# A change to a kernel

A Trainium2 kernel in raw Bass. Each change is traced through the code before it is run; then its result is given, and at the end why.

## The inputs

From the reference program:

~~~python
D_MODEL = 1024
BATCH = 1
SEQ = 512
DEPTH = 2
GRID_W = 64
CTX_LEN = 256
HEAD_DIM = 64
ROPE_THETA = 10000.0
Q_BLOCK = 128
RMS_EPS = 1e-6
H_A = 8
NOPE_A = 64
ROPE_A = 32
V_A = 64
Q_LORA = 384
KV_LORA = 256
H_B = 8
KV_B = 2
G_B = H_B // KV_B
AB_IN = Q_LORA + KV_LORA + ROPE_A + H_B * HEAD_DIM + 2 * KV_B * HEAD_DIM
AB_OUT = H_A * V_A + H_B * HEAD_DIM
H_C = 16
WIN_R = 8
WIN_C = 16
C_WIDTH = H_C * HEAD_DIM
N_GROUPS = 4
EXPERTS_PER_GROUP = 8
N_EXPERTS = N_GROUPS * EXPERTS_PER_GROUP
TOP_K = 2
D_EXPERT = 512
MOE_BLOCK = 128
N_EVEN = (DEPTH + 1) // 2
N_ODD = DEPTH // 2
RET_HEADS = 4
RET_HEAD_DIM = 128
RET_CHUNK = 128
DSA_HEADS = 8
DSA_HEAD_DIM = 64
DSA_PATTERNS = ((128, 1), (512, 4), (2048, 16))
DSA_BLOCK = 128
T5_BUCKETS = 32
T5_MAX_DIST = 2048
MLSTM_HEADS = 4
MLSTM_HEAD_DIM = 256
MLSTM_CHUNK = 128
MLSTM_CONV = 4
D_FF = 2816
FFN_CONV = 3
LN_EPS = 1e-5
DEEPNORM_ALPHA = (2.0 * DEPTH) ** 0.25
DEEPNORM_BETA = (8.0 * DEPTH) ** -0.25
N_ODD_2 = DEPTH // 2
def setup_inputs(seed=0):
    out = dict(first_inputs(seed))
    for name, value in second_inputs(seed + 1).items():
        if name != "x":
            out[name + "_2"] = value
    return out
def setup_inputs(seed=0):
    import zlib
    import numpy as np
    out = dict(_drawn_inputs(seed))
    spreads = {}
    factors = {'norm_mix': 2.919,
     'mla_q_norm': 5.634,
     'mla_kv_norm': 3.095,
     'gqa_q_norm': 6.619,
     'gqa_k_norm': 6.248,
     'na_rpb': 8.0,
     'moe_b_rg': 8.0,
     'moe_b_re': 4.073,
     'rel_bias_2': 6.45,
     'odd_conv_w_2': 5.348,
     'ffn_conv_b_2': 8.0}
    for name, (base, spread) in spreads.items():
        noise = np.random.default_rng([zlib.crc32(name.encode()), seed]).standard_normal(out[name].shape)
        drawn = base * np.exp(spread * noise) if base else spread * noise
        out[name] = __import__('jax').numpy.asarray(drawn.astype(out[name].dtype))
    for name, factor in factors.items():
        out[name] = (out[name] * factor).astype(out[name].dtype)
    return out
~~~

## The kernel

This version passes the check below. Parts that the changes do not touch are left out, as marked.

~~~python
import math
from contextlib import ExitStack
import numpy as np
import concourse.bass as bass
from concourse import mybir
F32 = mybir.dt.float32
F32R = mybir.dt.float32r
I32 = mybir.dt.int32
ACT = mybir.ActivationFunctionType
ALU = mybir.AluOpType
AX = mybir.AxisListType
PART = 128
BANK = 512
D = 1024
DC = D // PART
CTX, SEQ = 256, 512
TOK = CTX + SEQ
CTX_T, SEQ_T, TOK_T = CTX // PART, SEQ // PART, TOK // PART
LAT = slice(CTX, TOK)
DEPTH = 2
GRID_W = 64
# ... lines 22 to 24 left out
H_B, KV_B, HEAD = 8, 2, 64
# ... lines 26 to 34 left out
SLOTS, SMALL = 64, 32
RET_H, RET_D = 4, 128
# ... lines 37 to 40 left out
D_FF, FFN_CONV = 2816, 3
FC = D_FF // PART
# ... lines 43 to 46 left out
QUADS, PAIR = PART // QUAD, 2 * QUAD
# ... lines 48 to 59 left out
    at = {}
    for b, entries in enumerate(PARAM_BLOCKS):
        r = 0
        for name, rows in entries:
# ... lines 64 to 112 left out
    half, slot = np.divmod(np.arange(PART, dtype=np.float32)[:, None], np.float32(SLOTS))
# ... lines 114 to 120 left out
    col = np.arange(GRID_W)
# ... lines 122 to 126 left out
    half = RET_D // 2
# ... lines 128 to 145 left out
    def __init__(self, n, src, dst, gain, bias, size, by_column=False):
        self.n, self.src, self.dst, self.gain, self.bias, self.inv_n, self.by_column = n, src, dst, gain, bias, 1.0 / size, by_column
class Ahead:
    def __init__(self, P, pieces, into=None):
        if into is None:
            P.ahead_loads += len(pieces)
        self.pieces, self.into = pieces, P.ahead_in if into is None else into
        self.arrived = 16 * (P.ahead_loads if into is None else len(pieces))
    def start(self, sp):
        for slot, source in self.pieces:
            sp.dma_start(slot, source).then_inc(self.into, 16)
    def wait(self, eng):
        eng.wait_ge(self.into, self.arrived)
class FirstSlab:
    PARTS = 2
    def __init__(self, nc, P, first, tiles, sem):
        self.nc, self.P, self.first = nc, P, first
        self.hi, self.lo = tiles
        self.rounded, self.split = sem("first_rounded"), sem("first_split")
        self.made = False
    def pool(self, pool):
        raw = raw_slab(self.P, 0)
# ... lines 168 to 175 left out
    def wait(self, eng):
        eng.wait_ge(self.split, self.PARTS)
# ... lines 178 to 180 left out
    def __init__(self, eng, sem):
        self.eng, self.sem, self.n = eng, sem, 0
# ... lines 183 to 186 left out
def scope(nc, ctx, tag):
    sems = []
    def release():
        for s in sems:
            nc.gpsimd.sem_clear(s)
            nc.release_semaphore(s)
    ctx.callback(release)
    def sb(name, shape, dt=F32):
        return ctx.enter_context(nc.sbuf_tensor(f"{tag}_{name}", shape, dt))
    def ps(name, shape):
        return ctx.enter_context(nc.psum_tensor(f"{tag}_{name}", shape, F32))
    def sem(name):
        sems.append(nc.alloc_semaphore(f"{tag}_{name}"))
        return sems[-1]
    return sb, ps, sem
def load_stage(nc, A, K, P, ada):
    with ExitStack() as ctx:
        sb, ps, sem = scope(nc, ctx, "load")
        tokens = sb("tokens", [PART, TOK_T, D])
        rows = sb("rows", [PART, len(PARAM_BLOCKS), PART])
        turned = [ps(f"turned{n}", [PART, 4, PART]) for n in range(4)]
        const_in, tokens_in, rows_in = sem("const_in"), sem("tokens_in"), sem("rows_in")
        turned_ready, act_done, dve_done = sem("turned_ready"), sem("act_done"), sem("dve_done")
# ... lines 210 to 216 left out
            for name, tile in (("ident", P.ident), ("ones", P.ones), ("pick", P.pick)):
# ... lines 218 to 297 left out
class Conditioning:
    GROUP = 4 * BANK
    GROUPS = DEPTH * 6 * D // (4 * BANK)
    def __init__(self, nc, A, P):
        self.nc, self.A, self.P = nc, A, P
        self.used, self.copied, self.turned, self.biased, self.scaled = (
            nc.alloc_semaphore("ada_" + n) for n in ("used", "copied", "turned", "biased", "scaled"))
        self.slot, self.into, self.arrival, self.reuses = {}, {}, {}, {}
    def place(self, tag, slots, units):
        into = [self.nc.alloc_semaphore(f"ada_{tag}{n}") for n in range(len(slots))]
# ... lines 308 to 311 left out
    def scratch(self, sb):
        self.banks = ExitStack()
        self.rows = sb("rows", [PART, BANK])
        self.acc = [self.banks.enter_context(self.nc.psum_tensor(f"ada_acc{n}", [PART, BANK], F32)) for n in range(2)]
# ... lines 316 to 347 left out
        P, V, n = self.P, self.nc.vector, self.GROUP // PART
        at = P.col["b_ada"] + g * n
# ... lines 350 to 361 left out
    def __init__(self, ada, fetched, units, done):
        self.ada, self.fetched, self.units, self.done = ada, fetched, units, done
# ... lines 364 to 378 left out
    def __init__(self, nc, P, ada, sem):
        self.nc, self.P, self.ada, self.gained = nc, P, ada, sem
# ... lines 381 to 387 left out
        P = self.P
        at = P.col["gqa_q_norm"]
# ... lines 390 to 393 left out
    def __init__(self, nc, n):
        self.nc, self.m = nc, n // QUADS
# ... lines 396 to 407 left out
def norm_stage(nc, P, tag, jobs, eps, center=False, ahead=None, beside=None, group=None, squares_in=None, slab=None):
    C, n_tok = DC, sum(j.n for j in jobs)
    with ExitStack() as ctx:
        sb, ps, sem = scope(nc, ctx, tag)
        quads = [QuadRows(nc, j.n) for j in jobs]
        at = np.cumsum([0] + [j.n // QUADS for j in jobs]).tolist()
        cols = [slice(a, b) for a, b in zip(at, at[1:])]
        squares = [squares_in[:, :, 0:j.n] if squares_in is not None and n == len(jobs) - 1 else sb(f"squares{n}", [PART, C, j.n])
                   for n, j in enumerate(jobs)]
        root = sb("root", [PART, n_tok // QUADS])
# ... lines 418 to 422 left out
            mean, mean_spread = ps("mean", [PART, BANK]), ps("mean_spread", [PART, 2, BANK])
            mean_by_half = [mean_spread[:, :, 2 * a:2 * b] for a, b in zip(at, at[1:])]
        by_act, by_dve = sem("by_act"), sem("by_dve")
        summed, rooted, inverted, root_spread = sem("summed"), sem("rooted"), sem("inverted"), sem("root_spread")
# ... lines 427 to 524 left out
    def __init__(self, nc, P, gain, bias, eps, center):
        self.nc, self.P, self.gain, self.bias, self.eps, self.center = nc, P, gain, bias, eps, center
        self.quads, self.m = QuadRows(nc, SEQ), SEQ // QUADS
        self.x = [P.x[:, c, LAT] for c in range(DC)]
        self.squares = [P.h[:, c, 0:SEQ] for c in range(DC)]
        self.root, self.mean_rows = (P.h[:, n, SEQ:SEQ + self.m] for n in range(2))
        self.on_dve = [not center and c % 3 == 1 for c in range(DC)]
    def place(self, sem, single, pair):
        self.total, self.spread = single[:, 0:self.m], pair[:, :, 0:2 * self.m]
        self.table_loaded, self.mean_ready, self.mean_taken, self.mean_out, self.centered = (
            sem("norm_" + n) for n in ("table_loaded", "mean_ready", "mean_taken", "mean_out", "centered"))
        self.by_act, self.by_dve, self.summed, self.rooted, self.inverted, self.root_spread = (
            sem("norm_" + n) for n in ("by_act", "by_dve", "summed", "rooted", "inverted", "root_spread"))
        self.scaled, self.shifted = sem("norm_scaled"), sem("norm_shifted")
    def wait(self, eng):
        eng.wait_ge(self.scaled, DC)
# ... lines 541 to 557 left out
        eps = self.P.eps[:, self.eps:self.eps + 1]
# ... lines 559 to 567 left out
        self.nc.scalar.activation(self.root, self.total, ACT.Sqrt, scale=1.0 / D, bias=eps).then_inc(self.rooted, 1)
    def vector(self, dve):
        V = self.nc.vector
# ... lines 571 to 600 left out
def modulate_jobs(P, l, which, spans, by_column=False):
# ... lines 602 to 605 left out
        gain=[P.scale[:, l, which, c, w:w + 1] for c in range(DC)],
        bias=[P.mod[:, l, 3 * which * DC + c, w:w + 1] for c in range(DC)],
# ... lines 608 to 616 left out
    def __init__(self, slab, operands, shape, take, engine=None, finish=None):
        self.slab, self.operands, self.shape, self.take, self.engine, self.finish = slab, operands, shape, take, engine, finish
def split_stage(nc, P, tag, x, slabs, products, first, engines=("act", "dve"), banks=8, beside=None, slab=None, later=None, norm=None, lead=1, then=None,
                rotary=None, aside=None, last_low=None):
    n_x = x.shape[-1]
    with ExitStack() as ctx:
        sb, ps, sem = scope(nc, ctx, tag)
# ... lines 624 to 626 left out
        bank = [ps(f"bank{b}", [PART, BANK]) for b in range(banks)]
        raw_in = [sem(f"raw_in{n}") for n in range(2)]
        x_rounded, x_split, w_rounded, w_split = sem("x_rounded"), sem("x_split"), sem("w_rounded"), sem("w_split")
        first_rounded, first_split = sem("first_rounded"), sem("first_split")
        ready, step, finished = sem("ready"), sem("step"), sem("finished")
# ... lines 632 to 828 left out
def feature_slab(nc, products, slab, dst, spans, scale=None, func=None):
# ... lines 830 to 840 left out
def copy_to(nc, dst, scale=None):
# ... lines 842 to 865 left out
    def __init__(self, P, A, into, raw, hi, lo, sem):
        self.P, self.A, self.raw, self.hi, self.lo = P, A, raw, hi, lo
        self.landed, self.rounded, self.split = into, sem("wq_rounded"), sem("wq_split")
        self.QC = Q_LORA // PART
    def start(self, sp):
        heads = rows_of(self.A["mla_w_q_up"][0]).rearrange("p c (h e) -> p c h e", h=H_A)
        for c in range(self.QC):
            sp.dma_start(self.raw[:, c, 0:H_A * ROPE_A].rearrange("p (h e) -> p h e", h=H_A), heads[:, c, :, NOPE_A:]).then_inc(self.landed, 16)
            sp.dma_start(self.raw[:, c, H_A * ROPE_A:].rearrange("p (h e) -> p h e", h=H_A), heads[:, c, :, 0:NOPE_A]).then_inc(self.landed, 16)
# ... lines 875 to 883 left out
    def __init__(self, uses):
        self.at, self.need, self.made, self.done = {}, {}, {}, {}
        freed, made = [0, 0], 0
        for u, (name, ready, released) in enumerate(uses):
            self.at[name], self.need[name] = u % 2, freed[u % 2]
            made += ready
            self.made[name] = made
            freed[u % 2] += released
            self.done[name] = freed[u % 2]
# ... lines 893 to 896 left out
def up_stage(nc, P, A, K, ada, wq, cq, ckv, lows, kr, gq, gk, qa, ka, va, distances):
    QC, KVC, G = Q_LORA // PART, KV_LORA // PART, H_B // 2
    HALF, RING = TOK // 2, 3
    slots = Slots(UP_USES)
    with ExitStack() as ctx:
        sb, ps, sem = scope(nc, ctx, "up")
# ... lines 903 to 907 left out
        root = sb("root", [PART, 2, TOK // QUADS])
# ... lines 909 to 915 left out
        flat = va[:].rearrange("p t n -> p (t n)")
# ... lines 917 to 925 left out
        added, rooted, inverted, ckv_scaled = sem("added"), sem("rooted"), sem("inverted"), sem("ckv_scaled")
        ready, freed = sem("ready"), [sem(f"freed{n}") for n in range(2)]
        cos_done, rotated, copied = sem("cos_done"), sem("rotated"), sem("copied")
        distances.bias = sb("bias", [T5_BUCKETS + 1, DSA_H])
        distances.by_bucket = q_rope[0:T5_BUCKETS + 1, 0, 0:distances.SPAN]
        distances.ins, distances.made = sem("distance_ins"), sem("distance_made")
# ... lines 932 to 940 left out
        def gain(name, c=0):
# ... lines 942 to 1200 left out
            def square(n, x):
                if n >= RING:
                    act.wait_ge(added, n - RING + 1)
                S.activation(squares[n % RING], x, ACT.Square).then_inc(squared_by["act"], 1)
            def take_root(group, adds):
                act.wait_ge(added, adds)
                S.activation(root[:, group, :], total[:, group, 0:m], ACT.Sqrt, bias=P.eps[:, 0:1]).then_inc(rooted, 1)
# ... lines 1208 to 1263 left out
            def square(n, x):
                if n >= RING:
                    pool.wait_ge(added, n - RING + 1)
                G_.tensor_tensor(squares[n % RING], x, x, ALU.mult).then_inc(squared_by["pool"], 1)
# ... lines 1268 to 1294 left out
    def __init__(self, q, k, v, keys, at, first, out, bias=None, wide=0, tables=None):
        self.q, self.k, self.v, self.keys, self.at, self.first, self.out = q, k, v, keys, at, first, out
        self.bias, self.wide, self.tables = bias, wide, tables
        self.chunks = keys // PART
def grouped(tiles, make, out):
    return [make(t, t == 0, out if t == tiles - 1 else None) for t in range(tiles)]
def attention_stage(nc, P, tag, turns, ahead=None, tables=None, store=None, also=None, windows=None, rows=None):
    PIECE = 4
# ... lines 1303 to 1307 left out
    RING = LEAD + banks
    pieces = [-(-2 * t.chunks // PIECE) for t in turns]
    before = [sum(pieces[:k]) for k in range(N + 1)]
# ... lines 1311 to 1316 left out
        sb, ps, sem = scope(nc, ctx, tag)
# ... lines 1318 to 1494 left out
    def __init__(self, nc, P, kr, sem):
        self.nc, self.P, self.kr, self.m = nc, P, kr, TOK // QUADS
        self.ready, self.taken = sem("kr_ready"), sem("kr_taken")
# ... lines 1498 to 1507 left out
    def wait(self, eng):
        eng.wait_ge(self.taken, QUADS)
class ValueRows:
    STEPS = ((15, range(0, 4)), (16, range(4, TOK_T)))
    def __init__(self, nc, P, ada, units, by_feature, gv, made, weights, sem):
        self.nc, self.P, self.ada, self.units, self.by_feature, self.gv, self.made = nc, P, ada, units, by_feature, gv, made
        self.weights = weights
        self.turned, self.taken_rows = sem("gv_turned"), sem("gv_taken")
# ... lines 1516 to 1631 left out
PIECE = 4 * D_EXPERT
class Visit:
    def __init__(self, rank, number, small):
        self.rank, self.number, self.small = rank, number, small
class ExpertPlan:
    RING = 18
    OWN = 13
    def __init__(self, n_tok):
# ... lines 1640 to 1694 left out
class ExpertWeights:
    def __init__(self, nc, A, P, l, plan, sb, sem):
        self.nc, self.A, self.l, self.plan = nc, A, l, plan
        self.raw = [sb(f"raw{n}", [PART, PIECE])[:] for n in range(plan.OWN - 1)]
        self.raw += [P.h[:].rearrange("p c n -> p (c n)")[:, n * PIECE:(n + 1) * PIECE] for n in range(3)]
        self.raw += [P.ahead[:].rearrange("p c n -> p (c n)")[:, n * PIECE:(n + 1) * PIECE] for n in range(2)]
        self.late = sb("late", [PART, PIECE])[:]
        self.raw.append(self.late)
        self.raw_in = [sem(f"raw_in{n}") for n in range(plan.RING)]
# ... lines 1704 to 1713 left out
    def wait(self, pe, rank, k):
        n = self.plan.at[rank, k]
        pe.wait_ge(self.raw_in[self.plan.slot[n]], 16 * self.plan.nth[n])
    def piece(self, rank, k):
        return self.raw[self.plan.slot[self.plan.at[rank, k]]]
class RouteInputs:
    LOGITS = N_GROUPS + N_EXPERTS
    def __init__(self, A, K, l, plan, weights, sb, sem):
        self.A, self.K, self.l, self.plan, self.weights = A, K, l, plan, weights
        self.w_route = sb("w_route", [PART, DC, self.LOGITS])
        self.b_route = sb("b_route", [PART, self.LOGITS])
        self.earlier, self.count, self.slot = (sb(n, [PART, PART]) for n in ("earlier", "count", "slot"))
        self.token, self.tie, self.number = sb("token", [PART, TOK_T]), sb("tie", [PART, N_EXPERTS]), sb("number", [PART, 1])
        self.half_row, self.quarter_row = sb("half_row", [PART, plan.main]), sb("quarter_row", [PART, plan.main])
        self.w_in, self.consts_in = sem("w_in"), sem("consts_in")
        self.n_consts = 16 * 10
    def start(self, sp):
        sp.dma_start(self.w_route[:, :, 0:N_GROUPS], rows_of(self.A["moe_w_rg"][self.l])).then_inc(self.w_in, 16)
        sp.dma_start(self.w_route[:, :, N_GROUPS:], rows_of(self.A["moe_w_re"][self.l])).then_inc(self.w_in, 16)
        sp.dma_start(self.b_route[:, 0:N_GROUPS], self.A["moe_b_rg"][self.l:self.l + 1, :].to_broadcast([PART, N_GROUPS])).then_inc(self.consts_in, 16)
        sp.dma_start(self.b_route[:, N_GROUPS:], self.A["moe_b_re"][self.l:self.l + 1, :].to_broadcast([PART, N_EXPERTS])).then_inc(self.consts_in, 16)
        for name, t in (("earlier", self.earlier), ("count", self.count), ("slot", self.slot), ("token", self.token),
                        ("tie", self.tie), ("number", self.number)):
            sp.dma_start(t[:], self.K[name]).then_inc(self.consts_in, 16)
        for name, t in (("half_row", self.half_row), ("quarter_row", self.quarter_row)):
            sp.dma_start(t[:], self.K[name][:, 0:self.plan.main]).then_inc(self.consts_in, 16)
        for n in range(FIXED * PIECES):
            self.weights.fetch(sp, n, self.plan.order[n][0] - N_EXPERTS + FIXED)
def expert_stage(nc, A, K, P, l, first_tok, spans):
# ... lines 1743 to 1750 left out
    with ExitStack() as ctx:
# ... lines 1752 to 1754 left out
        raw = weights.raw
# ... lines 1756 to 1766 left out
        gathered, stored = P.pool_sems[l][0:2], P.pool_sems[l][2:4]
# ... lines 1768 to 1778 left out
        def half(s):
# ... lines 1780 to 1787 left out
        with ExitStack() as ctx:
# ... lines 1789 to 1864 left out
            RING, HALF = 3, DC // 2
# ... lines 1866 to 1887 left out
            turned = [feats_ps[:].rearrange("p c n -> p (c n)"), both_wide[:]]
            def carve(tile, at, *shape):
                size = math.prod(shape)
                flat = tile[:, at:at + size]
# ... lines 1892 to 1944 left out
            turned_ready, rows_act = passing("turned_ready"), passing("rows_act")
# ... lines 1946 to 1993 left out
            def _(pool):
# ... lines 1995 to 2010 left out
                def store(s):
# ... lines 2012 to 2054 left out
            def _(pe):
# ... lines 2056 to 2068 left out
                def row(t):
# ... lines 2070 to 2168 left out
            def _(act):
                def row(t):
# ... lines 2171 to 2415 left out
class WindowRows:
    LAST, PER = GRID_W - 1, 16
    def __init__(self, nc, A, K, P, sb, sem):
        self.nc, self.A, self.K, self.P = nc, A, K, P
        self.n_rows = H_C * REL_R // 2
        self.biases = sb("window_biases", [self.n_rows, 2, 2 * GRID_W - 1])
        self.outside = sb("window_outside", [self.n_rows, GRID_W, GRID_W])
        self.made = [sb(f"window_made{n}", [self.n_rows, self.PER, KEY_COLS]) for n in range(2)]
        self.cleared, self.ins, self.ready = sem("window_cleared"), sem("window_ins"), sem("window_ready")
        self.stored = [sem(f"window_stored{n}") for n in range(2)]
# ... lines 2426 to 2445 left out
    def store(self, sp):
# ... lines 2447 to 2454 left out
class WindowTables:
    FIRST, SECOND = 4, 10
    def __init__(self, P, sb, sem):
        self.P = P
        self.first = sb("first", [PART, COLUMN_TILES, self.FIRST, WIN_R * KEY_COLS])
        self.rest = None
        self.first_in = sem("first_in")
        self.second_in = [sem(f"second_in{j}") for j in range(COLUMN_TILES)]
        self.third_in = [sem(f"third_in{j}") for j in range(COLUMN_TILES)]
# ... lines 2464 to 2477 left out
    def wait(self, dve, i, j):
        if i == 0 and j == 0:
            dve.wait_ge(self.first_in, 32 * COLUMN_TILES * ROWS)
        if 2 * i == self.FIRST:
            dve.wait_ge(self.second_in[j], 32 * ROWS)
        if 2 * i == self.SECOND:
            dve.wait_ge(self.third_in[j], 32 * ROWS)
    def bias(self, h, j):
        return self.first[:, j, h, :] if h < self.FIRST else self.rest[:, j, h - self.FIRST, :]
class WindowValues:
    def __init__(self, nc, K, v, mixed, ends, sb, sem):
        self.nc, self.K, self.v, self.mixed, self.ends = nc, K, v, mixed, ends
        self.sides = sb("sides", [PART, 2])
        self.sides_in, self.left_ready, self.ready = sem("sides_in"), sem("left_ready"), sem("values_ready")
        self.made = 0
# ... lines 2493 to 2511 left out
def neighbourhood_attention(nc, P, tag, q, k, values, tables, ahead):
    N = H_C // 2 * COLUMN_TILES
    CHUNKS = (CTX + WIN_R * KEY_COLS) // PART
    KEYS = CHUNKS * PART
    RING = 3
    with ExitStack() as ctx:
# ... lines 2518 to 2523 left out
        turned = [ps(f"turned{n}", [PART, CHUNKS, PART]) for n in range(RING)]
# ... lines 2525 to 2527 left out
        turned_ready, turned_taken, mixed_ready, mixed_taken = (
            sem(n) for n in ("turned_ready", "turned_taken", "mixed_ready", "mixed_taken"))
        block = ctx.enter_context(nc.Block())
        def half(s):
# ... lines 2532 to 2539 left out
        def _(pe):
            def score(t):
                i, j = divmod(t, COLUMN_TILES)
                pieces = [None, *key_pieces(j)]
                for piece in pieces:
                    for s in range(2):
# ... lines 2546 to 2551 left out
                        else:
                            place, col, cols = piece
# ... lines 2554 to 2589 left out
        def _(act):
            def exponent(n):
                at = slot(n)
                act.wait_ge(topped, n + 1)
                nc.scalar.activation(raised[at], raised[at], ACT.Exp, bias=top[:, at:at + 1], scale=-1.0,
                                     accum_out=mass[:, at:at + 1]).then_inc(expd, 1)
# ... lines 2596 to 2616 left out
        def _(dve):
            V = nc.vector
            def find_top(n):
# ... lines 2620 to 2625 left out
                if n >= 4:
                    dve.wait_ge(turned_ready, n - 3)
                V.tensor_scalar(raised[at][:, 0:CTX], scores[at][:, 0:CTX], -1.0, -MASKED, ALU.mult, ALU.min,
                                accum_out=part_top[:, at:at + 1]).then_inc(part_topped, 1)
                dve.wait_ge(part_topped, n + 1)
                V.tensor_tensor_reduce(raised[at][:, CTX:], scores[at][:, CTX:], tables.bias(2 * i + s, j), -1.0, part_top[:, at:at + 1],
                                       ALU.add, ALU.min, accum_out=top[:, at:at + 1]).then_inc(topped, 1)
            def normalise(n):
                at = slot(n)
                dve.wait_ge(expd, n + 1)
                V.reciprocal(share[:, at:at + 1], mass[:, at:at + 1]).then_inc(shared, 1)
# ... lines 2637 to 2645 left out
def neighbourhood_mixer(nc, A, K, P, q, first, ahead, norms):
    with ExitStack() as ctx:
        sb, _, sem = scope(nc, ctx, "na")
# ... lines 2649 to 2665 left out
        with ExitStack() as low:
            sb, _, sem = scope(nc, low, "na_v")
# ... lines 2668 to 2671 left out
        sb, _, sem = scope(nc, ctx, "na_tab")
        tables.rest = sb("table", [PART, COLUMN_TILES, H_C - tables.FIRST, WIN_R * KEY_COLS])
        def values(j, c, h):
            cols = slice(h * HEAD, (h + 1) * HEAD)
# ... lines 2676 to 2684 left out
def window_slabs(P, w):
    return [[(raw_slab(P, n), rows_of(w)[:, :, at:at + HALF_SLAB])] for n, at in enumerate([*range(2 * D, 3 * D, HALF_SLAB), *range(0, 2 * D, HALF_SLAB)])]
def lat_norm_job(P, gain, bias):
    return [NormJob(n=SEQ, src=[P.x[:, c, LAT] for c in range(DC)], dst=[P.x[:, c, LAT] for c in range(DC)],
                            gain=[gain(c) for c in range(DC)], bias=None if bias is None else [bias(c) for c in range(DC)],
                    size=D)]
def final_norm(nc, P):
    at = P.col["norm_final"]
    return LatNorm(nc, P, lambda c: P.cols[:, at + c:at + c + 1], None, 0, False)
# ... lines 2694 to 2702 stand in the diff
        self.nc, self.A, self.K, self.P = nc, A, K, P
        self.rows = P.span[0:DSA_H, :]
    def store(self, sp):
        P = self.P
        sp.dma_start(P.t_dram.rearrange("h (p y) -> h p y", p=PART), self.rows.unsqueeze(1).to_broadcast([DSA_H, PART, self.SPAN])
                     ).then_inc(P.t_stored, 16)
        sp.wait_ge(P.t_stored, 16)
class Retention:
    STEPS = (((0, 0),), ((1, 0), (3, 3 * PART)), ((2, 0),))
    VALUES, SCORES, HEADS = 2 * RET_H, 3 * RET_H, 2
    def __init__(self, nc, K, P, sb, ps, sem, q, k, v, g, y, decay):
# ... lines 2714 to 2718 left out
        self.means, self.root = sb("means", [PART, SEQ_T, self.HEADS]), sb("root", [PART, SEQ_T])
# ... lines 2720 to 2724 left out
        self.swapped, self.turned, self.rotated = sem("swapped"), sem("turned"), sem("rotated")
        self.summed, self.centered = sem("summed"), sem("centered")
        self.scored, self.weighed, self.acc_ready, self.y_taken, self.squared = (
            sem(n) for n in ("r_scored", "weighed", "acc_ready", "y_taken", "squared"))
        self.totalled, self.rooted, self.inverted, self.spread, self.scaled, self.gated = (
            sem(n) for n in ("totalled", "rooted", "inverted", "spread", "scaled", "gated"))
# ... lines 2731 to 2739 left out
    def tensor(self, pe, n):
        T, j = self.nc.tensor, n - 2
        if 0 <= j < len(self.items):
            if j == 0:
                pe.wait_ge(self.tables_in, 32)
            if j >= 2:
                pe.wait_ge(self.turned, 2 * (j - 1))
# ... lines 2747 to 2864 left out
class DistanceTables:
    def __init__(self, P, sem, table):
        self.P, self.table = P, table
        self.table_in = [sem(f"table_in{i}") for i in range(DSA_H // 2)]
# ... lines 2869 to 2873 left out
def even_mixer(nc, A, K, P, first, ahead, slab, norm):
    with ExitStack() as ctx:
# ... lines 2876 to 2883 left out
        for n in range(7 * PER):
# ... lines 2885 to 2887 left out
            else:
                d, j0, scale = {0: (qk, 0, None), 1: (qk, RET_H, RET_D ** -0.5), 3: (g, 0, None), 4: (qkd, 0, HEAD ** -0.5),
# ... lines 2890 to 2911 left out
def convolved(nc, P, c, n_chunks, y):
# ... lines 2913 to 2915 left out
    def take(engine, result, link):
        ins = nc.vector.tensor_scalar(y, result, tap(0), None, ALU.mult)
        for back in range(1, ML_CONV):
            link(ins)
            ins = nc.vector.scalar_tensor_tensor(y[:, back:], result[:, 0:SEQ - back], tap(back), y[:, back:], ALU.mult, ALU.add)
        return ins
    return take
class MemoryGates:
    COLUMNS, FIRST, LOGS, LATE, SPREAD = 12, 14, 17, 19, 25
    HALF = SEQ // 2
    def __init__(self, nc, A, K, P, norm, sb, ps, sem, rows, key_log, minus_top, floor):
        self.nc, self.A, self.K, self.P, self.norm, self.ident = nc, A, K, P, norm, P.ident
        self.key_log, self.minus_top, self.floor = key_log, minus_top, floor
        (self.raw_i, self.raw_f, self.log_f, self.minus, self.low, self.tail, self.run, self.u, self.g, self.f_g,
         self.ones, self.row) = (rows[:, n, :] for n in range(12))
        self.bias_i, self.bias_f = sb("bias_i", [ML_H, 1]), sb("bias_f", [ML_H, 1])
        self.columns = P.cond[:, :, 0:2 * ML_H]
        self.pair = ps("spread", [PART, 2, BANK])
        self.spread = [self.pair[:, n, :] for n in range(2)]
        self.turned = self.spread[0][:, 0:SEQ_T * ML_H].rearrange("p (t h) -> p t h", h=ML_H)
        self.columns_in = sem("columns_in")
        self.made, self.raw_taken = sem("gates_made"), sem("raw_taken")
        (self.ins, self.step, self.tail_ready, self.tail_done, self.gates_ready, self.turned_ready, self.spread_ready,
         self.taken_u, self.taken_top, self.taken_floor) = (sem(n) for n in (
             "ins", "gate_step", "tail_ready", "tail_done", "gates_ready", "turned_ready", "spread_ready", "taken_u", "taken_top", "taken_floor"))
# ... lines 2941 to 3002 left out
    def tensor(self, pe, n):
# ... lines 3004 to 3021 left out
        elif 0 <= n - self.SPREAD - 1 < ML_H:
# ... lines 3023 to 3029 left out
            row = self.row[:, h * PART:(h + 1) * PART]
            T.matmul(self.spread[0][:], row, self.g, start=True, stop=True).then_inc(self.spread_ready, 1)
            T.matmul(self.spread[1][:], row, self.f_g, start=True, stop=True).then_inc(self.spread_ready, 1)
def memory_stage(nc, K, P, q, k, v, gate_o, key_log, minus_top, floor, ahead):
    DCH = ML_D // PART
    with ExitStack() as ctx:
# ... lines 3036 to 3087 left out
        def _(dve):
# ... lines 3089 to 3105 left out
            def finish(h, b):
                if b == 0:
                    largest(h)
                    invert(0)
                elif b == 1:
                    invert(1)
                    invert(2)
                elif b == 2:
                    invert(3)
                    gated(h, 0)
                else:
                    gated(h, 1)
# ... lines 3118 to 3134 left out
def odd_mixer(nc, A, K, P, first, ahead, slab, norm):
    with ExitStack() as ctx:
# ... lines 3137 to 3144 left out
        with ExitStack() as low:
            sb, ps, sem = scope(nc, low, "gates")
            rows = P.h[:].rearrange("p c n -> p (c n)")[0:ML_H].rearrange("p (k n) -> p k n", n=SEQ)
            gates = MemoryGates(nc, A, K, P, norm, sb, ps, sem, rows, key_log, minus_top, floor)
            products, whole = [], [slice(0, SEQ)]
            for n in range(WIDE // HALF_SLAB):
# ... lines 3151 to 3157 left out
                elif part == 2:
                    token_slab(nc, products, n, lambda t, at=at: v[:, t, at * HALF_SLAB:(at + 1) * HALF_SLAB], SEQ_T)
                else:
                    feature_slab(nc, products, n, lambda j, at=2 * at: o[:, at + j, :], whole, func=ACT.Sigmoid)
            split_stage(nc, P, "odd_in", P.x[:, :, LAT], half_slabs(P, w[:, 0:4 * ML_H * ML_D]), products, first, banks=6, beside=gates, slab=slab, norm=norm, lead=2)
        memory_stage(nc, K, P, qk[:, 0:QK // 2, :], qk[:, QK // 2:, :], v, o, key_log, minus_top, floor, ahead)
def up_pieces(A, P, l, s, j):
# ... lines 3165 to 3171 stand in the diff
    TURNS = (FC - 2) // RING
    with ExitStack() as ctx:
        sb, ps, sem = scope(nc, ctx, tag)
        hidden = sb("hidden", [PART, FC, SEQ])
        down = [sb(f"down{s}", [PART, D]) for s in range(RING)]
        ends = sb("ends", [PART, 2, D])
# ... lines 3178 to 3180 left out
        raw = P.ahead[:].rearrange("p (s n a) (b m) -> p s (n a b m)", s=2, n=2, m=PART)
# ... lines 3182 to 3189 left out
        def row_parts(flat):
            ends_at = [0, D, 2 * D, 2 * D + SEQ, 2 * D + 2 * SEQ]
            return [flat[:, lo:hi] for lo, hi in zip(ends_at, ends_at[1:])]
# ... lines 3193 to 3197 left out
        w_rounded, w_split, x_rounded, x_split = sem("w_rounded"), sem("w_split"), sem("x_rounded"), sem("x_split")
# ... lines 3199 to 3201 left out
        taps, shift = P.col[f"ffn_conv_w_2:{l}"], P.col["ffn_conv_b_2"] + l * FC
        if then is not None:
            @block.gpsimd
            def _(pool):
                pool.wait_ge(acc_step, 1)
                then.pool(pool)
            then.made = True
        @block.sync
        def _(sp):
            first.wait(sp)
            for s in range(2):
                sp.sem_inc(slab_in[s], 32)
            with sp.Fori(1, PAIRS) as i:
                for s in range(2):
                    sp.wait_ge(w_split, i * 2 + s - 1)
                    for slot, source in up_pieces(A, P, l, s, i * 2 + s):
                        sp.dma_start(slot, source).then_inc(slab_in[s], 16)
            for n, at in enumerate((0, (FC - 1) * PART)):
# ... lines 3220 to 3228 stand in the diff
                    sp.dma_start(down[s][:], w_down[bass.ds((i * RING + s + 1) * PART, PART), :]).then_inc(down_in[s], 16)
        @block.tensor
        def _(pe):
            def operands(s, n):
# ... lines 3233 to 3238 left out
            def multiply_first():
                slab.wait(pe)
# ... lines 3241 to 3246 left out
            def chunk(parts, j, start=False, stop=False):
                w_high, w_low, h_high, h_low = parts
                pe.wait_ge(split_done, j * 2 + 2)
                for c in range(DC):
                    if start and c == DC - 4:
                        pe.wait_ge(hidden_ready, FC + 1)
                    if start and c == DC - 2:
                        pe.wait_ge(conv_step, FC * FFN_CONV)
                    if start and c == DC - 1:
                        pe.wait_ge(hidden_ready, FC + 2)
                    m = slice(c * PART, (c + 1) * PART)
                    pairs = split_products([(w_high[:, m], w_low[:, m], h_high, h_low)])
                    for k, (lhs_t, rhs) in enumerate(pairs):
                        ins = nc.tensor.matmul(acc[c], lhs_t, rhs, start=start and k == 0, stop=stop and k == len(pairs) - 1)
                    if stop:
                        ins.then_inc(acc_done, 1)
                if not stop:
                    ins.then_inc(acc_step, 1)
            norm.tensor(pe)
            multiply_first()
            with pe.Fori(0, PAIRS - 1) as i:
                for s in (1, 0):
                    j = i * 2 + 2 - s
                    pe.wait_ge(w_split, j + 1)
                    pe.wait_ge(hidden_ready, j + 1)
                    multiply(s)
            pe.wait_ge(w_split, FC)
            pe.wait_ge(hidden_ready, FC)
# ... lines 3275 to 3281 left out
        def _(dve):
            V = nc.vector
            dve.sem_inc(hidden_ready, 2)
            def split(s, j, arrivals):
                hi, lo = (w[s][:].rearrange("p n c m -> p (n c m)") for w in (w_hi, w_lo))
                dve.wait_ge(slab_in[s], arrivals)
                V.tensor_copy(hi, raw[:, s]).then_inc(w_rounded, 1)
                dve.wait_ge(w_rounded, j + 1)
                V.tensor_tensor(lo, raw[:, s], hi.bitcast(F32), ALU.subtract).then_inc(w_split, 1)
            def convolve(s, i):
                j = i * 2 + s
                def col(at):
                    return P.cols[:, bass.ds(j + at, 1)]
# ... lines 3295 to 3328 left out
            slab.wait(dve)
            dve.sem_inc(w_rounded, 1)
            dve.sem_inc(w_split, 1)
# ... lines 3332 to 3354 left out
            dve.wait_ge(acc_step, FC - 2)
# ... lines 3356 to 3361 left out
        def _(act):
# ... lines 3363 to 3372 left out
                    silu(s, i)
            silu(0, PAIRS - 1)
            act.wait_ge(acc_ready, FC)
            act.wait_ge(down_in[0], 16)
            w_high, _, h_high, _ = parts_of[1]
# ... lines 3378 to 3423 stand in the diff
def build(nc, A, K, out):
    with ExitStack() as ctx:
        sb, _, _ = scope(nc, ctx, "all")
        P = Place(col=param_columns())
# ... lines 3428 to 3432 left out
        P.mod = sb("mod", [PART, DEPTH, 6 * DC, 2])
        P.scale = sb("scale", [PART, DEPTH, 2, DC, 2])
        P.gq_gain = sb("gq_gain", [PART, 1])
        P.eps = sb("eps", [PART, 2])
        P.root_table = sb("root_table", [PART, 1])
        P.ident, P.ones = (sb(n, [PART, PART]) for n in ("ident", "ones"))
        P.pick = sb("pick", [PART, 2, PART])
        P.ahead = sb("ahead", [PART, DC, BANK])
        P.ahead_in, P.ahead_loads = nc.alloc_semaphore("ahead_in"), 0
        P.zero, P.rows_cleared = sb("zero", [PART, 128]), nc.alloc_semaphore("rows_cleared")
        P.h_dram = nc.dram_tensor("h_rows", [TOK, D], F32, kind="Internal").ap()
        P.t_dram = nc.dram_tensor("t_rows", [DSA_H, PART * (SEQ + PART)], F32, kind="Internal").ap()
        P.w_dram = nc.dram_tensor("w_rows", [GRID_W, 2, H_C * REL_R, QUERY_COLS], F32, kind="Internal").ap()
        P.t_stored = nc.alloc_semaphore("t_stored")
        P.y_dram = nc.dram_tensor("y_rows", [Y_ROWS, D], F32, kind="Internal").ap()
        P.pool_sems = [[nc.alloc_semaphore(f"pool{l}_{n}") for n in range(8)] for l in range(DEPTH)]
# ... lines 3449 to 3459 left out
        with ExitStack() as conditioned:
# ... lines 3461 to 3466 left out
            with ExitStack() as early:
                sb, _, sem = scope(nc, early, "early")
# ... lines 3469 to 3471 left out
                norm_stage(nc, P, "mod0", modulate_jobs(P, 0, 0, both), 0, ahead=coming, group=FirstGroup(nc, P, ada, sem("gained")),
# ... lines 3473 to 3478 left out
        with ExitStack() as layer:
            sb, _, _ = scope(nc, layer, "na")
# ... lines 3481 to 3484 left out
            out_stage(nc, P, "na_out", slabs, q, whole, gated(1, CTX), coming)
        expert_stage(nc, A, K, P, 1, CTX, both[1:])
        P.o = P.h
        mixers = ((even_mixer, A["even_w_in_2"][0], A["even_w_out_2"][0]), (odd_mixer, A["odd_w_in_2"][0], A["odd_w_out_2"][0]))
        with ExitStack() as second:
            sb, _, _ = scope(nc, second, "second")
            tiles = [sb(f"first_{part}", [PART, DC, HALF_SLAB], F32R) for part in ("hi", "lo")]
            def first_slab(tag, first):
                _, _, sem = scope(nc, second, tag)
# ... lines 3494 to 3499 stand in the diff
                mixer(nc, A, K, P, first, coming, slab, norm)
                out_in, coming = coming, Ahead(P, up_pieces(A, P, l, 0, 0) + up_pieces(A, P, l, 1, 1))
                slab = first_slab(f"feed{l}", coming)
                out_stage(nc, P, f"deep_out{l}", slabs, P.o[:, :, LAT], whole, lambda j, t: add_deep(nc, P.x[:, j, LAT]), out_in, then=slab)
                feed_in, feed_slab, following = coming, slab, None
# ... lines 3505 to 3514 stand in the diff
    from concourse.bass_utils import run_bass_kernel_spmd
    nc = bacc.Bacc("TRN2", target_bir_lowering=False, num_devices=1)
    arrays, A, K = {}, {}, {}
    for kind, group, place in (("in", inputs, A), ("const", shape_constants(), K)):
        for name, value in group.items():
            a = np.ascontiguousarray(value)
            arrays[f"{kind}_{name}"] = a
            place[name] = nc.dram_tensor(f"{kind}_{name}", a.shape, mybir.dt.from_np(a.dtype), kind="ExternalInput").ap()
# ... lines 3523 to 3526 left out
~~~

## The check

Each version is built for the chip and then run in the instruction-level simulator with its race detector on. The run must end, and the outputs must be finite and agree with the reference within bounds. A version can fail by a data race, a semaphore race, a deadlock, NaN or inf, wrong values, a read of memory that it has not written, or a refusal by the build. The simulator fills memory that was never written with NaN and refuses most reads of bytes that still belong to an earlier tile. The race detector takes semaphore waits and drains, with what follows from them, as order. Queue order serves between TensorE's matmuls and transposes, except in the row-tile case below; on another engine it does not order a compute instruction's write after an earlier compute instruction's read, whatever the distance. It also counts as data races, when nothing orders them, two engines on one PSUM bank and 32-partition quadrant, reads included; two matmuls from different row tiles of one tiling mode into one bank and quadrant; and two Pool instructions in which different Q7 cores both read or both write the same 16 partitions, the cores being counted from each operand's start partition. A wait on an engine's compute instruction covers its earlier compute instructions. Most reads of SBUF or PSUM bytes last written under another tensor's name are refused, padding included.

## Change 1, to the kernel above

~~~diff
--- before.py
+++ after.py
@@ -2694,9 +2694,6 @@
 def layer_norm(nc, P, l, which):
     g, b = (P.col[n] + (2 * l + which) * DC for n in ("ln_g_2", "ln_b_2"))
     return LatNorm(nc, P, lambda c: P.cols[:, g + c:g + c + 1], lambda c: P.cols[:, b + c:b + c + 1], 1, True)
-def last_norm(nc, P):
-    g, b = (P.col[n] + (2 * DEPTH - 1) * DC for n in ("ln_g_2", "ln_b_2"))
-    norm_stage(nc, P, "last", lat_norm_job(P, lambda c: P.cols[:, g + c:g + c + 1], lambda c: P.cols[:, b + c:b + c + 1]), 1, center=True)
 class Distances:
     SPAN = SEQ + PART
     def __init__(self, nc, A, K, P):
@@ -3165,7 +3162,7 @@
     w = rows_of(A["ffn_w_up_2"][l])
     slot = P.ahead[:].rearrange("p (s n a) (b m) -> p s n (a b) m", s=2, n=2, m=PART)
     return [(slot[:, s, n], w[:, :, bass.ds(j * PART + n * D_FF, PART)]) for n in range(2)]
-def ffn_stage(nc, A, P, l, first, slab, norm, then):
+def ffn_stage(nc, A, P, l, first, slab, norm, then, last):
     tag = f"ffn{l}"
     PAIRS = FC // 2
     RING = 4
@@ -3220,9 +3217,11 @@
                 sp.dma_start(ends[:, n, :], w_down[at:at + PART, :]).then_inc(ends_in, 16)
             for s in range(RING):
                 sp.dma_start(down[s][:], w_down[(1 + s) * PART:(2 + s) * PART, :]).then_inc(down_in[s], 16)
+            sp.wait_ge(w_split, FC)
             if then is not None:
-                sp.wait_ge(w_split, FC)
                 then.first.start(sp)
+            if last is not None:
+                last.start(sp)
             with sp.Fori(1, TURNS) as i:
                 for s in range(RING):
                     sp.wait_ge(split_done, (i * RING + s + 2 - RING) * 2)
@@ -3378,46 +3377,89 @@
             nc.scalar.activation(w_high, down[0][:], ACT.Copy).then_inc(second_rounded, 1)
             nc.scalar.activation(h_high, hidden[:, 1, :], ACT.Copy).then_inc(second_rounded, 1)
             silu(1, PAIRS - 1)
-def store_stage(nc, P, out):
+class LastRows:
+    def __init__(self, nc, A, P):
+        flat = P.h[:].rearrange("p c n -> p (c n)")
+        self.A, self.gain, self.bias = A, flat[:, 0:D], flat[:, D:2 * D]
+        self.into = nc.alloc_semaphore("last_rows_in")
+    def start(self, sp):
+        for row, name in ((self.gain, "ln_g_2"), (self.bias, "ln_b_2")):
+            sp.dma_start(row, self.A[name][DEPTH - 1, 1:2, :].to_broadcast([PART, D])).then_inc(self.into, 16)
+    def wait(self, eng):
+        eng.wait_ge(self.into, 32)
+def last_stage(nc, P, last, out):
     with ExitStack() as ctx:
-        sb, ps, sem = scope(nc, ctx, "store")
-        rows = [sb(f"rows{n}", [PART, D]) for n in range(2)]
-        turned = [[ps(f"turned{n}{half}", [PART, BANK]) for half in range(2)] for n in range(2)]
-        turned_ready, act_done, dve_done = sem("turned_ready"), sem("act_done"), sem("dve_done")
-        stored = [sem(f"stored{n}") for n in range(2)]
+        sb, ps, sem = scope(nc, ctx, "last")
+        rows = [sb(f"rows{t}", [PART, D]) for t in range(SEQ_T)]
+        junk = sb("junk", [PART, D])
+        minus_mean, spent, root, inverse = (sb(n, [PART, SEQ_T]) for n in ("minus_mean", "spent", "root", "inverse"))
+        turned = [ps(f"turned{t}", [PART, 2, BANK]) for t in range(SEQ_T)]
+        turned_ready, meaned, squared, rooted = sem("turned_ready"), sem("meaned"), sem("squared"), sem("rooted")
+        table_loaded, gained, inverted, finished, stored = (sem(n) for n in ("table_loaded", "gained", "inverted", "finished", "stored"))
         block = ctx.enter_context(nc.Block())
+        PARTS = 2
+        def flat(t):
+            return turned[t][:].rearrange("p h m -> p (h m)")
+        def col(x, t):
+            return x[:, t:t + 1]
         @block.tensor
         def _(pe):
             for t in range(SEQ_T):
-                if t >= 2:
-                    pe.wait_ge(act_done, t - 1)
-                    pe.wait_ge(dve_done, t - 1)
                 for c in range(DC):
                     half, at = divmod(c * PART, BANK)
-                    last = nc.tensor.transpose(turned[t % 2][half][:, at:at + PART], P.x[:, c, CTX + t * PART:CTX + (t + 1) * PART], P.ident[:])
-                last.then_inc(turned_ready, 1)
+                    ins = nc.tensor.transpose(turned[t][:, half, at:at + PART], P.x[:, c, CTX + t * PART:CTX + (t + 1) * PART], P.ident[:])
+                ins.then_inc(turned_ready, 1)
         @block.scalar
         def _(act):
+            def mean(t):
+                act.wait_ge(turned_ready, t + 1)
+                if t > 0:
+                    act.wait_ge(squared, t)
+                nc.scalar.activation(junk[:], flat(t), ACT.Copy, scale=-1.0 / D, accum_out=col(minus_mean, t)).then_inc(meaned, 1)
+            def square(t):
+                act.wait_ge(meaned, t + 1)
+                nc.scalar.activation(junk[:], flat(t), ACT.Square, bias=col(minus_mean, t), accum_out=col(spent, t)).then_inc(squared, 1)
+            def take_root(t):
+                act.wait_ge(squared, t + 1)
+                nc.scalar.activation(col(root, t), col(spent, t), ACT.Sqrt, scale=1.0 / D, bias=P.eps[:, 1:2]).then_inc(rooted, 1)
+            nc.scalar.activation(P.root_table[:], P.eps[:, 1:2], ACT.Sqrt).then_inc(table_loaded, 1)
+            mean(0)
             for t in range(SEQ_T):
-                act.wait_ge(turned_ready, t + 1)
-                if t >= 2:
-                    act.wait_ge(stored[t % 2], 16 * (t // 2))
-                nc.scalar.activation(rows[t % 2][:, 0:BANK], turned[t % 2][0][:], ACT.Copy).then_inc(act_done, 1)
+                square(t)
+                if t + 1 < SEQ_T:
+                    mean(t + 1)
+                take_root(t)
         @block.vector
         def _(dve):
+            V = nc.vector
+            def center(t):
+                dve.wait_ge(meaned, t + 1)
+                V.scalar_tensor_tensor(rows[t][:], flat(t), col(minus_mean, t), last.gain, ALU.add, ALU.mult).then_inc(gained, 1)
+            def finish(t, parts):
+                dve.wait_ge(rooted, t + 1)
+                V.reciprocal(col(inverse, t), col(root, t)).then_inc(inverted, 1)
+                dve.wait_ge(inverted, t + 1)
+                dve.wait_ge(gained, t + 1)
+                for n in range(parts):
+                    m = slice(n * D // parts, (n + 1) * D // parts)
+                    V.scalar_tensor_tensor(rows[t][:, m], rows[t][:, m], col(inverse, t), last.bias[:, m], ALU.mult, ALU.add).then_inc(finished, 1)
+            last.wait(dve)
+            center(0)
             for t in range(SEQ_T):
-                dve.wait_ge(turned_ready, t + 1)
-                if t >= 2:
-                    dve.wait_ge(stored[t % 2], 16 * (t // 2))
-                nc.vector.tensor_copy(rows[t % 2][:, BANK:], turned[t % 2][1][:]).then_inc(dve_done, 1)
+                if t + 1 < SEQ_T:
+                    center(t + 1)
+                finish(t, PARTS if t == SEQ_T - 1 else 1)
         @block.sync
         def _(sp):
-            for t in range(SEQ_T):
-                sp.wait_ge(act_done, t + 1)
-                sp.wait_ge(dve_done, t + 1)
-                sp.dma_start(out[0, t * PART:(t + 1) * PART, :], rows[t % 2][:]).then_inc(stored[t % 2], 16)
-            for n in range(2):
-                sp.wait_ge(stored[n], 16 * (SEQ_T // 2))
+            for t in range(SEQ_T - 1):
+                sp.wait_ge(finished, t + 1)
+                sp.dma_start(out[0, t * PART:(t + 1) * PART, :], rows[t][:]).then_inc(stored, 16)
+            t = SEQ_T - 1
+            for n in range(PARTS):
+                m = slice(n * D // PARTS, (n + 1) * D // PARTS)
+                sp.wait_ge(finished, SEQ_T + n)
+                sp.dma_start(out[0, t * PART:(t + 1) * PART, m], rows[t][:, m]).then_inc(stored, 16)
+            sp.wait_ge(stored, 16 * (SEQ_T - 1 + PARTS))
 class Place:
     def __init__(self, col):
         self.col = col
@@ -3494,6 +3536,7 @@
                 return FirstSlab(nc, P, first, tiles, sem)
             coming = ahead(half_slabs(P, mixers[0][1]))
             slab, norm = first_slab("mixer0", coming), final_norm(nc, P)
+            last = LastRows(nc, A, P)
             for l, (mixer, w_in, w_out) in enumerate(mixers):
                 slabs = half_slabs(P, w_out)
                 first, coming = coming, ahead(slabs)
@@ -3505,10 +3548,9 @@
                 if l + 1 < DEPTH:
                     coming = ahead(half_slabs(P, mixers[l + 1][1][:, 0:4 * ML_H * ML_D]))
                     slab = following = first_slab(f"mixer{l + 1}", coming)
-                ffn_stage(nc, A, P, l, feed_in, feed_slab, layer_norm(nc, P, l, 0), following)
+                ffn_stage(nc, A, P, l, feed_in, feed_slab, layer_norm(nc, P, l, 0), following, last if following is None else None)
                 norm = layer_norm(nc, P, l, 1)
-        last_norm(nc, P)
-        store_stage(nc, P, out)
+        last_stage(nc, P, last, out)
 _OUT = ((1, SEQ, D), "float32")
 def kernel(**inputs):
     import concourse.bacc as bacc
~~~

### Trace

1. The diff, hunk by hunk.
- Hunk 1 removes `last_norm`, the centred `norm_stage` on `P.x[:, c, LAT]`.
- Hunk 2 adds the argument `last` to `ffn_stage`.
- Hunk 3 makes `sp.wait_ge(w_split, FC)` unconditional and adds `last.start(sp)` after it.
- Hunk 4 adds `LastRows` (gain `flat[:, 0:D]` and bias `flat[:, D:2*D]` of `P.h`, semaphore `last_rows_in`). It replaces `store_stage` with `last_stage`: SBUF `rows0..3`, `junk`, `minus_mean`, `spent`, `root`, `inverse`; PSUM `turned0..3` of shape [128, 2, 512]; semaphores `turned_ready`, `meaned`, `squared`, `rooted`, `table_loaded`, `gained`, `inverted`, `finished`, `stored`.
- Hunk 5 builds `last`.
- Hunk 6 passes `last` to the final `ffn_stage` only and calls `last_stage`.

2. The new wait in `ffn_stage`. FC = 2816/128 = 22. For l = 0 the same wait already stood under `then is not None`. For l = 1, can `w_split` reach 22? The PE block has `pe.wait_ge(w_split, FC)` in every layer, so it does. Can SP block something the splits need? The splits need `slab_in`, and all of those DMAs are issued in the `Fori(1, PAIRS)` loop before this wait. No cycle forms.

3. The DMA into `P.h`. `P.h` has at least 768 columns per chunk, since it is read as three pieces of 2048 floats. With 768 columns, floats 0..2047 cover chunks 0, 1 and columns 0..511 of chunk 2. `LatNorm` keeps `squares` in `P.h[:, c, 0:SEQ]` and `root`, `mean_rows` at column 512 of chunks 0 and 1, so the DMA overwrites them. Is the norm finished by then?
- SP has waited for `w_split >= 22`, a Vector increment.
- The last split waits on `slab_in`, and PE runs `norm.tensor(pe)` before `multiply_first()`.
- Whether Vector's splits stand behind its norm work and behind PE's multiplies is decided in lines 3295 to 3354, which are left out. No finding rests on it.
- `P.o = P.h` is read in `out_stage`, an earlier block.

The bytes are written under the name `P.h` and read under it. `last.wait(dve)` waits for 32, which two DMAs of 16 supply, and no other increment exists.

4. PSUM space. Each `turned[t]` is 1024 floats, 4 KiB per partition, two banks. Four tiles use 8 banks, exactly 16 KiB. The `ffn_stage` scope has released its banks by then, so the allocation fits. `turned[0]` holds banks 0 and 1, `turned[1]` banks 2 and 3, and so on.

5. PE. For t = 0, c = 0..3 give half 0 with at = 0, 128, 256, 384, and c = 4..7 give half 1. All 1024 columns are written. Each transpose lies inside one bank and is fp32. The increment of `turned_ready` sits on the last transpose, and the Trainium skill, "PSUM — Partial Sum Buffer", states that matmuls complete in program order. The removed waits `act_done` and `dve_done` guarded reuse of a tile, and every t now has its own tile. PE writes `turned[1]` while other engines read `turned[0]`, which lies in other banks.

6. Operand legality.
- `activation` reads `flat(t)`, 1024 PSUM floats across two banks. The Trainium skill, "Advanced Engine Details and Errata", states that trn2 can read several banks in one instruction.
- `ACT.Copy` carries an immediate scale and `accum_out`, with no bias. The Trainium skill does not say that this combination is refused, and the step is left open on that point.
- `center` has one PSUM tensor input, an SBUF pointer scalar and an SBUF tensor, all from partition 0. That respects the limit of one PSUM tensor input.
- `finish` reads `rows[t]` in place with `last.bias`, both from partition 0.

7. The Scalar queue by hand. The order is table load, mean(0), square(0), mean(1), root(0), square(1), mean(2), root(1), square(2), mean(3), root(2), square(3), root(3).
- `junk`: square(t) waits `meaned >= t+1`, and mean(t) waits `squared >= t`, so every write follows the previous one.
- `minus_mean[t]` is written by mean(t) and read by square(t) after the `meaned` wait.
- `spent[t]` is read after `squared >= t+1`.
- The counts end at `meaned` = `squared` = `rooted` = 4, each from one engine in steps of 1.

8. The Vector queue by hand. The order is center(0), center(1), finish(0), center(2), finish(1), center(3), finish(2), finish(3) in two parts. `finish(t)` waits for `rooted`, `inverted` and `gained` at t+1. `finished` reads 1, 2, 3 after t = 0..2, then 4 and 5. SP waits for 1, 2, 3, then `SEQ_T + n` = 4, 5. `stored` totals 16 × 5 = 80, matching `16 * (SEQ_T - 1 + PARTS)`, and only the full total is waited on. No wait is left unmet.

9. Values. mean gives −Σx/1024. Square with bias −mean sums (x − mean)². root is sqrt(var + eps[1]), the same eps index 1 that `last_norm` used. The output is (x − mean) · gain · inverse + bias. The row `[DEPTH-1, 1]` is index 2·1+1 = 3 = `2*DEPTH - 1`, as before. The arithmetic matches a layer norm.

10. Two engines on `turned[t]`. Are Scalar's and Vector's reads of one tile ordered?
- `square(0)`: `act.wait_ge(meaned, 1)`, then reads `flat(0)`, banks 0 and 1, all 128 partitions.
- `center(0)`: `last.wait(dve)`, `dve.wait_ge(meaned, 1)`, then reads `flat(0)`, the same banks and quadrants.
- Both are released by the same increment, that of mean(0).
- Vector has waited on neither `squared` nor `rooted` before center(0). Its first such wait is `rooted >= 1` in finish(0), two instructions later.
- Scalar never waits on `gained` anywhere in its block.

So no semaphore orders square(0) against center(0). The old `store_stage` avoided this by giving Scalar half 0 and Vector half 1, separate tensors in separate banks. The Trainium skill, "PSUM — Partial Sum Buffer", states that a Scalar read with a Vector read on one bank and quadrant is a collision, and the check counts it as a data race, reads included.

11. Later trips. center(1) waits `meaned >= 2`. That covers mean(1) and square(0), but not square(1), which reads `flat(1)`. center(3) follows finish(1), so it knows `rooted >= 2` and `meaned >= 4`, while square(3) comes later on Scalar with no wait on Vector. The unordered pair recurs for t = 1, 2, 3.

12. Weighing. The pair square(0) and center(0) lacks an order on every schedule, because the detector goes by semaphore waits and none joins them. The earlier candidates are only possible. One is the DMA over the norm's scratch in `P.h`, whose ordering lines are left out, and it would be a data race as well. The other is a refusal of `Copy` with `accum_out`, which nothing printed supports. Counts, space and values close. The forecast is a data race, a PSUM bank conflict between Scalar and Vector on `turned[0]` in `last_stage`.

Verdict before the run: it fails with a data race (chance of passing: 4 in 100).

### Result

The version failed with a data race.

~~~text
PsumBankConflict: PSUM bank conflict (core 0): Activation READ(last_turned0) and the earlier DVE READ(last_turned0) both use PSUM bank 0, partitions 0-31, and nothing orders them: the earlier instruction is DVE instruction #2457 and engine Activation is only synchronized with DVE instructions through #2456.
Prior Instruction I-26702 : DVE TensorScalarPtr wait:S[last_meaned]>=1 out=[dt.float32@last_rows0_set:[[1024, 128], [1, 1024]]] in=[dt.float32@last_turned0_set:[[1024, 128], [1, 1024]], dt.float32@last_minus_mean_set:[[4, 128], [1, 1]], dt.float32@all_h_set:[[6144, 128], [1, 1024]]] op0=AluOpType.add reverse0=False op1=AluOpType.mult reverse1=False apply_transpose=False is_tensor_scalar_addr=False is_scalar_tensor_tensor=True is_tensor_tensor_scan=False negate_second_output=False  update:S[last_gained]++1
Current Instruction I-26674 : ACT Activation wait:S[last_meaned]>=1 out=[dt.float32@last_junk_set:[[1024, 128], [1, 1024]], dt.float32@last_spent_set:[[4, 128], [1, 1]]] in=[dt.float32@last_turned0_set:[[1024, 128], [1, 1024]], dt.float32@last_minus_mean_set:[[4, 128], [1, 1]], 1, 0] func=ActivationFunctionType.Square  update:S[last_squared]++1
~~~

## Trying a fix

Step 10 found it: I-26702 is `center(0)`, DVE #2457, and I-26674 is `square(0)`; both wait for `last_meaned` >= 1 and read `last_turned0`, bank 0. Scalar knows DVE only through #2456. Making `center(t)` wait for `squared` also covers step 11's later tiles.

~~~diff
--- before.py
+++ after.py
@@ -3434,5 +3434,5 @@
             V = nc.vector
             def center(t):
-                dve.wait_ge(meaned, t + 1)
+                dve.wait_ge(squared, t + 1)
                 V.scalar_tensor_tensor(rows[t][:], flat(t), col(minus_mean, t), last.gain, ALU.add, ALU.mult).then_inc(gained, 1)
             def finish(t, parts):
~~~

`squared >= t + 1` puts `center(t)` after both Scalar reads of `turned[t]`, and it covers the earlier `mean(t)` that writes `minus_mean`. No Scalar access to that tile follows. `squared` reaches 4 without any wait on Vector, so no cycle forms, and no space changes. The remaining risk is a fault hidden behind this one, likeliest the DMA into `P.h` over the norm's scratch, whose order rests partly on left-out lines. Chance of passing: 90 in 100.

The patched version passed the check.

The run confirms the cure: with `dve.wait_ge(squared, t + 1)`, `center(t)` follows both Scalar reads of `turned[t]`, for every t, and the check passes; the patched version was not run on a chip. It gives up the overlap of `center(t)` with `square(t)` on one tile. The risk that the forecast saw in the DMA into `P.h` did not show as a fault.

## Why change 1 failed

The rule is that two engines may not touch one PSUM bank and quadrant unordered, reads included. The check states it, and the Trainium skill, "PSUM — Partial Sum Buffer", reports `PSUM_COLLISION` on trn2 for a Scalar read against a Vector read, mostly with wrong data read. A chip would be harmed whenever the two reads overlap (not run). Before the change, each engine read its own PSUM tensor.

The trace in hindsight. Step 10 decided it: "no semaphore orders square(0) against center(0)", and that holds.

Step 3 left open the order of the DMA into `P.h`, which left-out lines decide, and worked with 768 columns; the message's row of 6144 = 8 × 768 confirms that width. The patched version keeps `LastRows` and its DMA unchanged and passed the check, so the race detector found no fault there. Step 6's open doubt is settled for the build: `ACT.Copy` with `accum_out` is accepted, and it stands in the patched version too. Step 11's repeats for t = 1, 2, 3 were not reported, since the message gives t = 0 alone; they follow from the same lines.

To carry over. When a change lets two engines touch one PSUM bank, list every access to that bank, reads included, and check that each cross-engine pair on a common 32-partition quadrant is ordered by semaphore waits or drains. Two reads released by the same increment are not ordered with each other by it.
